# A change to a kernel

A Trainium2 kernel in raw Bass. Each change is traced through the code before it is run; then its result is given, and at the end why.

## The inputs

From the reference program:

~~~python
D_MODEL = 1024
BATCH = 1
SEQ = 256
DEPTH = 2
HEAD_DIM = 64
N_HEADS_A = 8
N_HEADS_B = 8
N_KV_B = 2
GQA_GROUP = N_HEADS_B // N_KV_B
DILATED_BRANCHES = ((128, 1), (512, 4), (2048, 16))
SWA_WINDOW = 128
BLK = 128
ROPE_THETA = 10000.0
D_FF = 3584
N_EXPERTS = 8
TOP_K = 2
RMS_EPS = 1e-5
WIDTH_A = N_HEADS_A * HEAD_DIM
WIDTH_B = N_HEADS_B * HEAD_DIM
KV_WIDTH_B = N_KV_B * HEAD_DIM
MIX_WIDTH = WIDTH_A + WIDTH_B
IN_SIZES = (WIDTH_A, WIDTH_A, WIDTH_A, WIDTH_B, KV_WIDTH_B, KV_WIDTH_B)
IN_WIDTH = sum(IN_SIZES)
IN_SPLITS = tuple(int(c) for c in np.cumsum(IN_SIZES)[:-1])
N_DENSE = (DEPTH + 1) // 2
N_MOE = DEPTH // 2
DEPTH_2 = 1
CTX_LEN = 256
GRID_W = 64
N_HEADS = 8
D_ATTN = N_HEADS * 2 * HEAD_DIM
D_HYENA = D_MODEL
SHORT_CONV = 3
FILTER_EMB = 33
FILTER_ORDER = 64
DECAY_TARGET = 1e-2
FAST_DECAY_PCT = 0.3
SLOW_DECAY_PCT = 1.5
D_FF_2 = 2816
Q_BLOCK = 128
N_MOD = 9
N_PROJ = 3 * D_HYENA + 3 * D_ATTN + 2 * D_MODEL
EPS = 1e-6
_drawn_inputs = setup_inputs
def setup_inputs(seed=0):
    out = dict(first_inputs(seed))
    for name, value in second_inputs(seed + 1).items():
        if name != "x":
            out[name + "_2"] = value
    return out
def setup_inputs(seed=0):
    import zlib
    import numpy as np
    out = dict(_drawn_inputs(seed))
    spreads = {}
    factors = {'mix_norm_a': 3.757,
     'mix_norm_b': 3.913,
     'sinks': 4.783,
     'ffn_norm': 3.191,
     'final_norm': 2.795,
     'b_ada_2': 3.733,
     'norm_g_2': 4.8,
     'hy_conv_b_2': 36.881,
     'filt_b1_2': 4.479,
     'filt_b2_2': 4.377,
     'filt_b3_2': 3.135,
     'filt_freq_2': 8.0,
     'lambda_k1_2': 24.632,
     'subln_g_2': 64.0,
     'lambda_q2_2': 3.835,
     'lambda_k2_2': 6.613}
    for name, (base, spread) in spreads.items():
        noise = np.random.default_rng([zlib.crc32(name.encode()), seed]).standard_normal(out[name].shape)
        drawn = base * np.exp(spread * noise) if base else spread * noise
        out[name] = jnp.asarray(drawn.astype(out[name].dtype))
    for name, factor in factors.items():
        out[name] = (out[name] * factor).astype(out[name].dtype)
    return out
~~~

## The kernel

This version passes the check below. Parts that the changes do not touch are left out, as marked.

~~~python
import math
from contextlib import ExitStack
import numpy as np
import concourse.bass as bass
from concourse import mybir
F32 = mybir.dt.float32
F32R = mybir.dt.float32r
I32 = mybir.dt.int32
U32 = mybir.dt.uint32
ALU = mybir.AluOpType
ACT = mybir.ActivationFunctionType
X = mybir.AxisListType.X
P = 128
SEQ = 256
D = 1024
# ... lines 16 to 21 left out
NE = 8
QKV = 2304
BW = 512
FB = 256
# ... lines 26 to 36 left out
def shape_constants():
# ... lines 38 to 59 left out
    first = {k: v for k, v in parts.items()}
# ... lines 61 to 80 left out
    wt = np.full(L, 2.0)
# ... lines 82 to 100 left out
    def pack(ps):
        at, cols, off = {}, [], 0
        for n, m in ps.items():
# ... lines 104 to 109 left out
def build(nc, t, out, AT1, N1, AT2, N2):
    ctx = ExitStack()
    with ctx:
        def sb(name, shape, dt=F32):
            return ctx.enter_context(nc.sbuf_tensor(name, shape, dt))
        def sem(name):
            return ctx.enter_context(nc.semaphore(name))
# ... lines 117 to 122 left out
        ringB = sb("ringB", [P, 2, FB // P, D])
# ... lines 124 to 161 left out
            n = int(np.prod(shape))
            assert off + n <= AR_N, (off, n)
            v = arena[:, off:off + n]
            if len(shape) == 1:
                return v
            if len(shape) == 2:
                return v.rearrange("p (a b) -> p a b", a=shape[0])
            return v.rearrange("p (a b c) -> p a b c", a=shape[0], b=shape[1])
        vec_row = arow[:, :, :].rearrange("p w n -> p (w n)")
        qkv = ar(0, TILES, QKV)
        qr = ar(4608, TILES, 14 * P)
        qkT = ar(8192, 14, SEQ)
        S = [ar(11776, 4, 384), ar(16896, 4, 384)]
        PT = ar(13312, 4, 384)
        O = ar(14848, TILES, D)
        xgT = ar(0, KC, P)
        ye = ar(1024, D)
        sel = ar(2048, TILES, P)
        selg = ar(2304, TILES, P)
        selgT = ar(2560, TILES, P)
        chosen = ar(2816, TILES, NE)
        KF = ar(0, 5, D)
        c2 = ar(5120, N2)
        H0 = 5120 + N2
        hs, hd, ha = ar(H0, TILES, D), ar(H0 + 2048, TILES, D), ar(H0 + 4096, TILES, D)
        flt = ar(H0 + 6144, 1024)
        decay = ar(H0 + 6144 + 1024, D)
        H0 -= D
        x0T, uT = ar(H0, KC, SEQ), ar(H0 + 2048, KC, SEQ)
        utok = ar(H0 + 4096, TILES, D)
        Y = ar(H0 + 6144, 4, D)
        assert H0 + 6144 + 4096 <= AR_N
        YH = ar(0, TILES, D)
        V2 = ar(2048, 4, D)
        qT2 = ar(6144 + 256, KC, SEQ)
        kT2 = ar(8192 + 256, KC, 2 * SEQ)
        kraw = ar(12288 + 256, 4, D)
        qraw = ar(16384 + 256, TILES, D)
        E2 = ar(12288 + 256, 2, 2, 512)
        PT2 = ar(12288 + 256 + 2048, 2, 512)
        O2 = qraw
        SGh, SGd = ringB[:, 0, :, :], ringB[:, 1, :, :]
        Kc, Vc = gateG[:, 0:2, :], cs
        YD = ar(2048, TILES, D)
        def kv_dst(tt, n, cols):
            return kraw[:, tt, n * BW:n * BW + cols] if n < 2 else V2[:, tt, (n - 2) * BW:(n - 2) * BW + cols]
        def qk_dst(q):
            c, who = q // 3, q % 3
            return qT2[:, c, :] if who == 0 else kT2[:, c, (who - 1) * SEQ:who * SEQ]
        ps = ctx.enter_context(nc.psum_tensor("ps", [P, 8, 512], F32))
        def k1(name):
            o, n = AT1[name]
            return c1[:, o:o + n]
        def k2(name):
            o, n = AT2[name]
            return c2[:, o:o + n]
        ident = k1("ident")
        ones = k1("ones")
        consts_in, vecs_in, x_in, ctx_in, rows_in = (sem(n) for n in ("consts_in", "vecs_in", "x_in", "ctx_in", "rows_in"))
# ... lines 221 to 226 stand in the diff
        row_copied, spread, spread_copied, gain_in, pool_step, mods_ready = (sem(n) for n in ("row_copied", "spread", "spread_copied", "gain_in", "pool_step", "mods_ready"))
        act_step, dve_step = sem("act_step"), sem("dve_step")
        ang_ready, table_ready = sem("ang_ready"), sem("table_ready")
        x_ready = sem("x_ready")
        nrm_std, nrm_xn, nt_tp, nt_act, nt_dve = (sem(n) for n in ("nrm_std", "nrm_xn", "nt_tp", "nt_act", "nt_dve"))
        pj_act, pj_dve = sem("pj_act"), sem("pj_dve")
        silu_done, h_ready, tp_done, hdT_ready, down_done, acc_free = (sem(n) for n in ("silu_done", "h_ready", "tp_done", "hdT_ready", "down_done", "acc_free"))
        A_high, A_split = sem("A_high"), sem("A_split")
        B_high, B_low = sem("B_high"), sem("B_low")
        hd_high = sem("hd_high")
        xs_high, xs_split, xr_high, xr_split, xg_high, xg_split = (sem(n) for n in ("xs_high", "xs_split", "xr_high", "xr_split", "xg_high", "xg_split"))
        gcol_ready = sem("gcol_ready")
        rope_ready, qt_tp, qt_act, qt_dve = (sem(n) for n in ("rope_ready", "qt_tp", "qt_act", "qt_dve"))
        sc_done, nm_ready, e_ready, p_ready = (sem(n) for n in ("sc_done", "nm_ready", "e_ready", "p_ready"))
        pt_done, pt_act, pt_dve, pv_done, o_done = (sem(n) for n in ("pt_done", "pt_act", "pt_dve", "pv_done", "o_done"))
        rt_done, rt_ready, rt_exp = sem("rt_done"), sem("rt_ready"), sem("rt_exp")
        slot_mm, most_ready, col_ready, sel_ready, selg_ready = (sem(n) for n in ("slot_mm", "most_ready", "col_ready", "sel_ready", "selg_ready"))
        gathered, xg_ready, selg_tp, selgT_ready, mixed_back, added = (sem(n) for n in ("gathered", "xg_ready", "selg_tp", "selgT_ready", "mixed_back", "added"))
        f_mm, f_arg, f_sin, f_dec, f_h = (sem(n) for n in ("f_mm", "f_arg", "f_sin", "f_dec", "f_h"))
        k_mm, k_copied, rn_mm = sem("k_mm"), sem("k_copied"), sem("rn_mm")
        z_used, ut_tp, ut_copied, u_mm, y_ready, i_mm, i_used = (sem(n) for n in ("z_used", "ut_tp", "ut_copied", "u_mm", "y_ready", "i_mm", "i_used"))
        lam_ready, sl_sq, sl_std = sem("lam_ready"), sem("sl_sq"), sem("sl_std")
        s2_mm, s2_max, s2_exp, s2_p, s2_tp, s2_pt, s2_pv, s2_o = (sem(n) for n in ("s2_mm", "s2_max", "s2_exp", "s2_p", "s2_tp", "s2_pt", "s2_pv", "s2_o"))
        gates_open = sem("gates_open")
        y_mixed = sem("y_mixed")
        out_done = sem("out_done")
        a, b, s, f, ja, jd, q, xc = 0, 0, 0, 0, 0, 0, 0, 0
        ph = {}
        A_LANDED, TILES_THROUGH, landed, through = [], [], [[0, 0], [0, 0]], 0
        SPLIT = {}
        def take(nb, loads, tiles):
            nonlocal a, through
            for _ in range(nb):
                landed[a % 2][0] += 16 * loads
                A_LANDED.append(landed[a % 2][0])
                through += tiles
                TILES_THROUGH.append(through)
                a += 1
        def proj(name, nb, tiles=2, by="both"):
            nonlocal ja, jd
            ph[name] = dict(a=a, nb=nb, ja=ja, jd=jd, td=through, tiles=tiles, by=by)
            take(nb, 1, tiles)
            ja += {"both": nb * tiles // 2, "act": nb * tiles, "dve": 0}[by]
# ... lines 270 to 276 stand in the diff
            xc += 1 if times == 1 else 0
            b += nb * times
            s += nb * TILES * times
            f += times
        def ada(l):
            ph[f"ada{l}"] = dict(a=a, td=through)
            take(NADA // 2, 1, 1)
        proj("in0", 5)
        ada(0)
        proj("out0", 2, by="dve")
        ffn("dense", NB1)
        proj("in1", 5)
        ada(1)
        proj("out1", 2, by="dve")
        ffn("moe", NB1, NE)
        ffn("ff0c", NB2)
        ffn("ff0x", NB2)
        proj("kvc", 4, by="act")
        ph["z"] = dict(a=a, nb=6, td=through)
        take(6, 1, 4)
        proj("hyo", 2)
        proj("q2", 2)
        proj("kv2", 4)
        proj("gt2", 4, by="act")
        proj("dao", 2, by="dve")
        proj("wo", 2)
        ffn("ff1", NB2)
        NORMS = ["attn0", "mix0", "ffn0", "attn1", "mix1", "ff0c", "ffn1", "ff0x", "mixc", "mixx", "ff1"]
        call = {n: i for i, n in enumerate(NORMS)}
        XR = {n: i + 1 for i, n in enumerate(["out0", "dense", "out1", "moe", "final", "ff0c", "ff0x", "mixer", "ff1"])}
        SQ = {n: i + 1 for i, n in enumerate(["attn0", "mix0", "ffn0", "attn1", "mix1", "ff0c", "ffn1", "final", "ff0x", "ff0c_out", "mixc",
                                              "ff0x_out", "mixx", "wo_out", "ff1", "ff1_out"])}
        COL_OF = {m: j for j, m in enumerate((0, 1, 3, 4, 6, 7))}
        GATE_OF = {2: ((0, 0), (1, 1)), 5: ((2, 0),), 8: ((3, 0),)}
        UNITS = [1 if n // 2 in COL_OF else len(GATE_OF[n // 2]) for n in range(NADA)]
        def units_before(n):
            return sum(UNITS[:n])
        VROWS = (120, 96, 72)
        def qk_bank(c):
            return (2, 3, 0, 1)[c % 4] if c < 8 else 2 + c % 2
        def pairs(eng, nb, first=0, straight=False):
            lo, hi = first // 2, nb // 2
            if straight:
                for n in range(2 * lo, 2 * hi):
                    yield n, n // 2, n % 2
            elif hi - lo > 1:
                with eng.Fori(lo, hi) as i:
                    for u in range(2):
                        yield i * 2 + u, i, u
            elif hi - lo == 1:
                for u in range(2):
                    yield 2 * lo + u, lo, u
            if nb % 2:
                yield nb - 1, nb // 2, 0
        def blocks(eng, nb, body, head=1):
            m = (nb - 1) // 2
            for i in range(head):
                body(i, 0, False)
                body(i, 1, False)
            with eng.Fori(head, m) as i:
# ... lines 337 to 342 left out
        def thru(p, T, e, i, u, tt, back=0):
            return ffn_count(p, T, e, i, u, tt, back) + (p["td"] - p["s"])
        def started(v):
            return not isinstance(v, int) or v > 0
# ... lines 347 to 357 left out
                ins.then_inc(self.sm, 1)
                self.n += 1
                self.eng.wait_ge(self.sm, self.n)
        block = ctx.enter_context(nc.Block())
        @block.sync
        def _(sp):
            w2d = lambda ap: ap.rearrange("(k p) n -> p k n", p=P)
            def half_free(a, h):
                if a - 2 in SPLIT:
                    sp.wait_ge(A_split, 2 * SPLIT[a - 2] + h + 1)
                elif h == 0:
                    sp.wait_ge(A_lo_free, a - 1)
                else:
                    sp.wait_ge(tile_done, TILES_THROUGH[a - 2])
            def load_A(a, n, w, width=BW, first=0):
                v = w2d(w)
                for h in range(2):
                    if a >= 2:
                        half_free(a, h)
                    sl = slice(4 * h, 4 * h + 4)
                    sp.dma_start(ringA[:, a % 2, sl, 0:width], v[:, sl, bass.ds(n * BW + first, width)]).then_inc(A_full[a % 2][h], 16)
            def load_proj(p, w, first=0):
                for n in range(p["nb"]):
                    load_A(p["a"] + n, n, w, first=first)
            def load_ffn(p, wg, wu, wd, e=0):
                nb = p["nb"]
                vd = wd.rearrange("(k p) n -> p k n", p=P)
                def A(n, i, u):
                    a0 = p["a"] + u
                    for h in range(2):
                        if isinstance(i, int) and i == 0 and a0 - 2 not in SPLIT:
                            half_free(a0, h)
                        else:
                            sp.wait_ge(A_split, e * (2 * nb) + i * 4 + (2 * (p["q"] + u) - 3 + h))
                        sl = slice(4 * h, 4 * h + 4)
                        sp.dma_start(ringA[:, a0 % 2, sl, 0:FB], w2d(wg)[:, sl, bass.ds(n * FB, FB)]).then_inc(A_full[a0 % 2][h], 16)
                        sp.dma_start(ringA[:, a0 % 2, sl, FB:BW], w2d(wu)[:, sl, bass.ds(n * FB, FB)]).then_inc(A_full[a0 % 2][h], 16)
                def B(n, i, u):
                    b0 = p["b"] + u
                    v = e * nb + i * 2 + (b0 - 1)
                    if started(v):
                        sp.wait_ge(B_low, v)
                    sp.dma_start(ringB[:, b0 % 2, :, :], vd[:, bass.ds(n * 2, 2), :]).then_inc(B_full[b0 % 2], 16)
                A(0, 0, 0)
                A(1, 0, 1)
                B(0, 0, 0)
                A(2, 1, 0)
                B(1, 0, 1)
                A(3, 1, 1)
                B(2, 1, 0)
                with sp.Fori(2, nb // 2) as i:
                    A(i * 2, i, 0)
                    B(i * 2 - 1, i - 1, 1)
                    A(i * 2 + 1, i, 1)
                    B(i * 2, i, 0)
                m = nb // 2
                if nb % 2:
                    A(nb - 1, m, 0)
                    B(nb - 2, m - 1, 1)
# ... lines 417 to 423 stand in the diff
                    g, up = wg(e), wu(e)
                    for h in range(2):
                        if isinstance(e, int) and isinstance(i, int) and i == 0:
                            half_free(a0, h)
                        else:
                            sp.wait_ge(A_split, e * (2 * nb) + i * 4 + (2 * (p["q"] + u) - 3 + h))
# ... lines 430 to 456 stand in the diff
            for n, r in rows:
                sp.dma_start(vst[at:at + r, 0, :], t[n].rearrange("(r q) -> r q", q=P)).then_inc(vecs_in, 16)
                at += r
            sp.dma_start(vst[0:72, 1, :], t["hy_conv_w_2"].rearrange("(r q) -> r q", q=P)).then_inc(vecs_in, 16)
            sp.dma_start(vst[72:96, 1, :], t["hy_conv_b_2"].rearrange("(r q) -> r q", q=P)).then_inc(vecs_in, 16)
            sp.dma_start(vst[0:72, 2, :], t["b_ada_2"].rearrange("(r q) -> r q", q=P)).then_inc(vecs_in, 16)
            sp.dma_start(c1[:, :], t["const1"]).then_inc(consts_in, 16)
            sp.dma_start(x[:, :, :], t["x"].rearrange("(t p) n -> p t n", p=P)).then_inc(x_in, 16)
            sp.dma_start(posi[:, :], t["positions"].rearrange("(t p) -> p t", p=P), allow_slow_non_contiguous=True).then_inc(x_in, 16)
            for l in range(2):
                wi = t["w_in"][l * D:(l + 1) * D, :]
                p = ph[f"in{l}"]
                for n in range(5):
                    load_A(p["a"] + n, n, wi, FB if n == 4 else BW)
                    if l == 0 and n == 1:
                        sp.dma_start(fnrow[:, :], t["final_norm"].partition_broadcast(P)).then_inc(rows_in, 16)
                        sp.dma_start(sinkr[:, :, :].rearrange("p a b -> p (a b)"), t["sinks"].partition_broadcast(P)).then_inc(rows_in, 16)
                        sp.dma_start(rout[:, :, :], w2d(t["router"])).then_inc(rows_in, 16)
                        sp.dma_start(cs[:, :, :], t["ctx_2"].rearrange("(t p) n -> p t n", p=P)).then_inc(ctx_in, 16)
                for n in range(NADA // 2):
                    load_A(ph[f"ada{l}"]["a"] + n, NADA // 2 * l + n, t["w_ada_2"])
                load_proj(ph[f"out{l}"], t["w_out"][l * D:(l + 1) * D, :])
# ... lines 479 to 485 stand in the diff
            kvc = lambda n: load_A(ph["kvc"]["a"] + n, n % 2, t["w_in_2"], first=(5 if n < 2 else 4) * D)
            kvc(0)
            kvc(1)
            sp.wait_ge(x_ready, XR["ff0x"])
            sp.dma_start(c2[:, :], t["const2"]).then_inc(c2_in, 16)
            sp.dma_start(flt[0:33, 0:64], t["filt_w1_2"]).then_inc(filt_in, 16)
            sp.dma_start(flt[0:64, 64:128], t["filt_w2_2"]).then_inc(filt_in, 16)
            sp.dma_start(flt[0:64, 128:192], t["filt_w3_2"]).then_inc(filt_in, 16)
            for n, nm in enumerate(("filt_b1_2", "filt_b2_2", "filt_b3_2", "filt_freq_2")):
                sp.dma_start(flt[0:64, 192 + n:193 + n], t[nm].rearrange("(p o) -> p o", o=1), allow_slow_non_contiguous=True).then_inc(filt_in, 16)
            kvc(2)
            sp.wait_ge(nt_tp, 8 * (call["mixx"] + 1))
            sp.dma_start(xn[0:64, :, :].rearrange("p a b -> p (a b)"), t["filt_w4_2"]).then_inc(w4_in, 16)
            kvc(3)
            load_proj(ph["z"], t["w_in_2"])
            load_proj(ph["hyo"], t["w_hy_out_2"])
            sp.wait_ge(i_used, KC)
            for n, nm in enumerate(("lambda_q1_2", "lambda_k1_2", "lambda_q2_2", "lambda_k2_2")):
                sp.dma_start(small[:, 64 * n:64 * n + 64], t[nm].partition_broadcast(P)).then_inc(rope2_in, 16)
            sp.dma_start(small[:, 256:384], t["subln_g_2"].partition_broadcast(P)).then_inc(rope2_in, 16)
            o = AT2["cos2"][0]
            sp.dma_start(arena[:, 6144:6400], t["const2"][:, o:o + 256]).then_inc(rope2_in, 16)
            load_proj(ph["q2"], t["w_in_2"], 3 * D)
            load_proj(ph["kv2"], t["w_in_2"], 4 * D)
            load_proj(ph["gt2"], t["w_in_2"], 6 * D)
            load_proj(ph["dao"], t["w_da_out_2"])
            load_proj(ph["wo"], t["w_o_2"])
            sp.wait_ge(y_mixed, 4)
            load_ffn(ph["ff1"], t["w_ff_in_2"][D:2 * D, 0:FF2], t["w_ff_in_2"][D:2 * D, FF2:2 * FF2], t["w_ff_out_2"][FF2:2 * FF2, :])
            sp.wait_ge(x_ready, XR["ff1"])
            sp.dma_start(out.rearrange("(t p) n -> p t n", p=P), x[:, :, :]).then_inc(out_done, 16)
            sp.wait_ge(out_done, 16)
        @block.tensor
        def _(pe):
            mm = nc.tensor.matmul
            tr = nc.tensor.transpose
            def norm(c):
                for k in range(KC):
                    if k == 0:
                        pe.wait_ge(nrm_xn, c + 1)
                    if k >= 2:
                        ev = nt_act if k % 2 == 0 else nt_dve
                        pe.wait_ge(ev, 4 * c + k // 2)
                    for tt in range(TILES):
                        last = tr(ps[:, 2 + k % 2, tt * P:(tt + 1) * P], xn[:, tt, k * P:(k + 1) * P], ident)
                    last.then_inc(nt_tp, 1)
            def norm_ready(c):
                pe.wait_ge(nt_act, 4 * (c + 1))
                pe.wait_ge(nt_dve, 4 * (c + 1))
            def project(p, lhs, bank=lambda u, tt: 4 + 2 * u + tt, last_cols=BW, between=None):
                nb, T = p["nb"], p["tiles"]
                if p["ja"]:
                    pe.wait_ge(pj_act, p["ja"])
                    pe.wait_ge(pj_dve, p["jd"])
                for n, i, u in pairs(pe, nb, straight=not p["ja"]):
                    a0 = p["a"] + u
                    cols = last_cols if nb % 2 and isinstance(n, int) and n == nb - 1 else BW
                    for tt in range(T):
                        if not (isinstance(n, int) and n < 2):
# ... lines 545 to 554 left out
            def feed(p, lhs, T, e=0, ready=None, xsm=None, after=None, head=1, leads=True, drains=True):
# ... lines 556 to 584 left out
                def down(i, u):
                    first = isinstance(i, int) and i == 0 and u == 0
                    for tt in range(T):
# ... lines 588 to 591 left out
                        if tt == 0:
                            pe.wait_ge(B_low, e * nb + i * 2 + (p["b"] + u + 1))
# ... lines 594 to 614 left out
            moe = ph["moe"]
# ... lines 616 to 625 left out
            def scatter(e, tt):
                if tt == 0:
                    pe.wait_ge(selgT_ready, e + 1)
                    pe.wait_ge(acc_free, e + (moe["f"] + 1))
# ... lines 630 to 636 left out
            def expert(e):
# ... lines 638 to 648 left out
                feed(moe, lambda l, tt, k: xgs[:, l, k, :], 1, e, 2 * e + 1, xg_split, after, head=2, leads=first, drains=final)
# ... lines 650 to 788 left out
            with pe.If(pe.value_load(most[0:1, 0:1], min_val=0, max_val=SEQ) < CAP + 1):
                gather(0)
                expert(0)
                with pe.Fori(1, NE - 1) as e:
# ... lines 793 to 796 left out
            with pe.Else():
                with pe.Fori(0, NE - 1) as e:
                    feed(moe, split_stream, 2, e, 1, xr_split)
                feed(moe, split_stream, 2, NE - 1, 1, xr_split)
            feed(ph["ff0c"], split_stream, 2, ready=2 * ph["ff0c"]["xc"] + 1, xsm=xs_split)
            norm(call["ff0x"])
            feed(ph["ff0x"], split_stream, 2, ready=2 * ph["ff0x"]["xc"] + 1, xsm=xs_split)
# ... lines 804 to 955 left out
                for q in range(4):
                    last = tr(ps[:, 2, q * P:(q + 1) * P], E2[:, n % 2, 0, q * P:(q + 1) * P], ident)
                last.then_inc(s2_tp, 1)
                gates_part(n)
                pe.wait_ge(s2_pt, n + 1)
                if n:
                    pe.wait_ge(s2_o, n)
                for q in range(4):
                    last = mm(ps[:, 0, 0:P], PT2[:, n % 2, q * P:(q + 1) * P], (V2 if q < 2 else Vc)[:, q % 2, h * P:(h + 1) * P], start=q == 0, stop=q == 3)
                last.then_inc(s2_pv, 1)
            for c in range(KC):
                if c == 0:
                    pe.wait_ge(sl_std, 2)
                q = 24 + c
                pe.wait_ge(qt_act if q % 2 == 0 else qt_dve, 14 + q // 2)
                for tt in range(TILES):
                    last = tr(ps[:, 2 + q % 2, tt * P:(tt + 1) * P], O2[:, tt, c * P:(c + 1) * P], ident)
                last.then_inc(qt_tp, 1)
            pe.wait_ge(qt_act, 30)
            pe.wait_ge(qt_dve, 30)
            project(ph["dao"], lambda tt, k: hcT[:, k, tt * P:(tt + 1) * P])
            for c in range(KC):
                if c % 4 == 0:
                    pe.wait_ge(y_mixed, c // 2 + 2)
                q = 32 + c
                pe.wait_ge(qt_act if q % 2 == 0 else qt_dve, 14 + q // 2)
                for tt in range(TILES):
                    last = tr(ps[:, 2 + q % 2, tt * P:(tt + 1) * P], YH[:, tt, c * P:(c + 1) * P], ident)
                last.then_inc(qt_tp, 1)
            pe.wait_ge(qt_act, 34)
            pe.wait_ge(qt_dve, 34)
            project(ph["wo"], lambda tt, k: hcT[:, k, tt * P:(tt + 1) * P])
            norm(call["ff1"])
            feed(ph["ff1"], split_stream, 2, ready=2 * ph["ff1"]["xc"] + 1, xsm=xs_split)
        @block.gpsimd
        def _(pool):
            G = nc.gpsimd
            ch = Chain(pool, pool_step)
            pool.wait_ge(vt_copied, 1)
            pool.wait_ge(spread_copied, units_before(NADA))
            for m, j in COL_OF.items():
                last = G.tensor_tensor(modT[:, j, :, :], modT[:, j, :, :], vcol[:, 2, 8 * m:8 * m + 8].unsqueeze(2).broadcast_to([P, KC, 2]), ALU.add)
            ch.done(last)
            for j in range(3):
                for who in range(2):
                    ch.done(G.tensor_scalar(adaS[:, j, who, :], modT[:, 2 * j + 1, :, who], 1.0, None, ALU.add))
                    last = G.tensor_tensor(adaS[:, j, who, :], adaS[:, j, who, :], vcol[:, 0, 48 + 16 * j:56 + 16 * j], ALU.mult)
                ch.done(last)
            pool.sem_inc(mods_ready, 1)
            for w, (gain, bias, rows_, fac) in enumerate(((1, 2, (0, 1), 0.5), (3, 5, (2,), 1.0), (5, 8, (3,), 0.5))):
                pool.dma_start(vec_row, t["b_ada_2"][bias * D:(bias + 1) * D].partition_broadcast(P)).then_inc(gain_in, 16)
                pool.wait_ge(gain_in, 32 * w + 16)
                for g in rows_:
                    ch.done(G.tensor_tensor(gateG[:, g, :], gateG[:, g, :], vec_row, ALU.add))
                pool.dma_start(vec_row, t["norm_g_2"][gain * D:(gain + 1) * D].partition_broadcast(P)).then_inc(gain_in, 16)
                for g in rows_:
                    ch.done(G.tensor_scalar(gateG[:, g, :], gateG[:, g, :], fac, None, ALU.mult))
                pool.wait_ge(gain_in, 32 * w + 32)
# ... lines 1014 to 1019 stand in the diff
            ch = Chain(act, act_step)
            def squares(src, nparts, eps, dst=None):
                n = D // nparts
                for tt in range(TILES):
                    for q in range(nparts):
                        j = tt * nparts + q
                        ch.done(A(xn[:, tt, q * n:(q + 1) * n] if dst is None else dst(tt, q), src(tt)[:, q * n:(q + 1) * n], ACT.Square, accum_out=ss[:, j:j + 1]))
                A(std[:, 0:2 * nparts], ss[:, 0:2 * nparts], ACT.Sqrt, bias=epsc[eps], scale=1.0 / n).then_inc(nrm_std, 1)
            epsc = {1e-5: small[:, 500:501], 1e-6: small[:, 501:502]}
            def norm(c, wait, src, scale, bias=None, dst=None, nparts=1, eps=1e-5, parts=False):
                for sm, v in wait:
                    act.wait_ge(sm, v)
                stats(c, [], src, nparts, eps)
                chunks(c, scale, bias, dst, parts)
            def stats(c, wait, src, nparts=1, eps=1e-5):
                for sm, v in wait:
                    act.wait_ge(sm, v)
                if c:
                    act.wait_ge(nt_tp, 8 * c)
                squares(src, nparts, eps)
            def chunks(c, scale, bias, dst, parts=False):
                for k in range(0, KC, 2):
                    act.wait_ge(nt_tp, 8 * c + k + 1)
                    kw = {} if bias is None else dict(bias=bias(k))
                    A(dst[:, k, :], ps[:, 2 + k % 2, 0:SEQ], ACT.Copy if bias is None else ACT.Identity, scale=scale(k), **kw).then_inc(nt_act, 1)
                    if parts and k % 4 == 2:
                        h = k // 4
                        act.wait_ge(nt_act, 4 * c + 2 * (h + 1))
                        act.wait_ge(nt_dve, 4 * c + 2 * (h + 1))
                        A(xs[:, 0, 4 * h:4 * h + 4, :], dst[:, 4 * h:4 * h + 4, :], ACT.Copy).then_inc(xs_high, 1)
            def copy_out(p, dst, func=ACT.Copy, last_cols=BW, bank=lambda u, tt: 4 + 2 * u + tt, straight=True):
                nb, T = p["nb"], p["tiles"]
                for n, i, u in pairs(act, nb, straight=straight):
                    cols = last_cols if nb % 2 and isinstance(n, int) and n == nb - 1 else BW
                    for tt in range(0, T, 2 if p["by"] == "both" else 1):
                        act.wait_ge(tile_done, i * (2 * T) + (u * T + tt + 1 + p["td"]))
                        A(dst(tt, n, cols), ps[:, bank(u, tt), 0:cols], func).then_inc(pj_act, 1)
            def A_parts(p, e, i, u, h):
                act.wait_ge(A_full[(p["a"] + u) % 2][h], e * (16 * p["nb"]) + i * 32 + A_LANDED[p["a"] + u])
                if h == 0:
                    act.wait_ge(A_lo_free, e * p["nb"] + i * 2 + (p["a"] + u))
                else:
                    act.wait_ge(tile_done, e * (2 * p["nb"]) + i * 4 + TILES_THROUGH[p["a"] + u - 1])
                A(As[:, h, 0, :, :], ringA[:, (p["a"] + u) % 2, 4 * h:4 * h + 4, :], ACT.Copy).then_inc(A_high, 1)
            def x_parts(src, c, high=xs_high):
                act.wait_ge(nt_act, 4 * (c + 1))
                act.wait_ge(nt_dve, 4 * (c + 1))
                for h in range(2):
                    A(xs[:, 0, 4 * h:4 * h + 4, :], src[:, 4 * h:4 * h + 4, :], ACT.Copy).then_inc(high, 1)
            def feed(p, T, e=0, ahead=False, head=1, leads=True, drains=True, before=None, split_rows=None):
                nb = p["nb"]
                def hidden(i, u):
                    for tt in range(T):
                        act.wait_ge(tp_done, ffn_count(p, T, e, i, u, tt))
                        v = ffn_count(p, T, e, i, u, tt, 1)
                        if started(v):
                            act.wait_ge(down_done, v)
                        A(hds[:, tt if T == 2 else u, 0, :, :].rearrange("p a b -> p (a b)"), ps[:, 2 + tt, 0:FB], ACT.Copy).then_inc(hd_high, 2 // T)
                def body(i, u, last):
                    if before and isinstance(i, int):
                        before(2 * i + u)
                    if not (leads and isinstance(i, int) and i == 0 and u == 0):
                        hidden(*((i, 0) if u else (i - 1, 1)))
                    nxt = (i + 1, 0) if u else (i, 1)
                    if not last or ahead:
                        A_parts(p, e, *nxt, 0)
                    if last and split_rows:
                        split_rows(0)
                    for tt in range(T):
                        act.wait_ge(tile_done, thru(p, T, e, i, u, tt))
                        v = ffn_count(p, T, e, i, u, tt, 3 - T)
                        if started(v):
                            act.wait_ge(h_ready, v)
                        A(sg[:, tt if T == 2 else u, :], ps[:, tt if T == 2 else u, 0:FB], ACT.Silu).then_inc(silu_done, 2 // T)
                    if not last or ahead:
                        A_parts(p, e, *nxt, 1)
# ... lines 1096 to 1102 stand in the diff
                    A(Bs[:, :, 0, :], ringB[:, b0 % 2, :, :], ACT.Copy).then_inc(B_high, 1)
                    if last and drains:
                        hidden(i, u)
                blocks(act, nb, body, head)
            def spread_row(n):
                m, half = n // 2, n % 2
                for q in range(UNITS[n]):
                    act.wait_ge(spread, units_before(n) + q + 1)
                    if m in COL_OF:
                        A(modT[:, COL_OF[m], 4 * half:4 * half + 4, :], ps[:, 1, 0:8].rearrange("p (k w) -> p k w", w=2), ACT.Copy).then_inc(spread_copied, 1)
                    else:
                        A(gateG[:, GATE_OF[m][q][0], half * BW:(half + 1) * BW], ps[:, 1, :], ACT.Copy).then_inc(spread_copied, 1)
            def modulation(l, j):
                n = NADA // 2 * l + j
                act.wait_ge(tile_done, ph[f"ada{l}"]["td"] + j + 1)
                if n >= 2:
                    act.wait_ge(spread, units_before(n - 1))
                A(arow[:, n % 2, :], ps[:, 1, :], ACT.Copy).then_inc(row_copied, 1)
            def rows_part(e, h):
                act.wait_ge(xg_ready, 2 * e + (h + 1))
                A(xgs[:, 0, 4 * h:4 * h + 4, :], xgT[:, 4 * h:4 * h + 4, :], ACT.Copy).then_inc(xg_high, 1)
            def keep_y(e):
                act.wait_ge(down_done, e * (2 * NB1) + (ph["moe"]["s"] + 2 * NB1))
                A(ye[:, :], ps[:, 4:6, :].rearrange("p a b -> p (a b)"), ACT.Copy).then_inc(acc_free, 1)
            def expert(e):
                first, final = isinstance(e, int) and e == 0, isinstance(e, int) and e == NE - 1
                def before(n):
                    if n == 1 and not first:
                        keep_y(e - 1)
                    if n == NB1 - 1:
                        act.wait_ge(selg_tp, e + 1)
                        A(selgT[:, :, :].rearrange("p a b -> p (a b)"), ps[:, 3, 0:TILES * P], ACT.Copy).then_inc(selgT_ready, 1)
                feed(ph["moe"], 1, e, True, 2, first, final, before, None if final else lambda h: rows_part(e + 1, h))
                if final:
                    keep_y(e)
            col = lambda r: (lambda k: vcol[:, 0, r + k:r + k + 1])
            act.wait_ge(vt_copied, 1)
            A(cT[:, :, 0:2].rearrange("p k w -> p w k"), vcol[:, 0, 96:112].rearrange("p (w k) -> p w k", w=2), ACT.Silu).then_inc(c_silu, 1)
            act.wait_ge(ang_ready, 1)
            a4 = small[:, 0:128].rearrange("p (t f) -> p t f", t=TILES)
            for tt in range(TILES):
                A(sinT[:, tt, 32:64], a4[:, tt, 0:32], ACT.Sin)
                A(sinT[:, tt, 0:32], a4[:, tt, 0:32], ACT.Sin, scale=-1.0)
                A(cosT[:, tt, 0:32], a4[:, tt, 32:64], ACT.Sin)
                A(cosT[:, tt, 32:64], a4[:, tt, 32:64], ACT.Sin).then_inc(table_ready, 1)
            def mod_cols(j, who):
                return lambda k: adaS[:, j, who, k:k + 1], lambda k: modT[:, 2 * j, k, who:who + 1]
            for l in range(2):
                norm(call[f"attn{l}"], [(x_in, 32)] if l == 0 else [(x_ready, XR["dense"])], lambda tt: x[:, tt, :], col(8 * l), dst=hT)
                copy_out(ph[f"in{l}"], lambda tt, n, cols: qkv[:, tt, n * BW:n * BW + cols], last_cols=FB)
                def heads_out(c):
                    act.wait_ge(qt_tp, 14 * l + c + 1)
                    A(qkT[:, c, :], ps[:, qk_bank(c), 0:SEQ], ACT.Copy).then_inc(qt_act, 1)
                def exponentials(g, js):
                    o = 64 * (g % 2)
                    if js[0] == 0:
                        act.wait_ge(nm_ready, 4 * l + g + 1)
                    for j in js:
                        for tt in range(TILES):
# ... lines 1162 to 1197 left out
                p = ph["dense"] if l == 0 else ph["moe"]
# ... lines 1199 to 1207 left out
            with act.If(act.value_load(most[0:1, 0:1], min_val=0, max_val=SEQ) < CAP + 1):
# ... lines 1209 to 1211 left out
                with act.Fori(1, NE - 1) as e:
                    expert(e)
                expert(NE - 1)
            with act.Else():
                x_parts(hT, call["ffn1"], xr_high)
                with act.Fori(0, NE - 1) as e:
                    feed(ph["moe"], 2, e, True)
                feed(ph["moe"], 2, NE - 1, True)
            act.wait_ge(x_ready, XR["moe"])
# ... lines 1221 to 1235 left out
            def context_out(q):
                n, tt = q // 2, q % 2
                act.wait_ge(tile_done, ph["kvc"]["td"] + q + 1)
# ... lines 1239 to 1285 left out
            for n in range(16):
# ... lines 1287 to 1292 left out
                if n % 2:
                    tile, p = n // 2, ph["gt2"]
                    act.wait_ge(tile_done, p["td"] + tile + 1)
# ... lines 1296 to 1319 left out
        def _(dve):
# ... lines 1321 to 1349 left out
            def copy_out(p, dst, last_cols=BW, bank=lambda u, tt: 4 + 2 * u + tt):
                nb, T = p["nb"], p["tiles"]
                for n, i, u in pairs(dve, nb, straight=True):
                    cols = last_cols if nb % 2 and n == nb - 1 else BW
                    for tt in range(1, T, 2):
                        dve.wait_ge(tile_done, n * T + tt + 1 + p["td"])
                        V.tensor_copy(dst(tt, n, cols), ps[:, bank(u, tt), 0:cols]).then_inc(pj_dve, 1)
            def add_out(p, between):
                for n in range(p["nb"]):
                    for tt in range(TILES):
                        dve.wait_ge(tile_done, 2 * n + tt + 1 + p["td"])
# ... lines 1361 to 1380 left out
            def feed(p, T, e=0, ahead=False, head=1, leads=True, drains=True, after=None, split_rows=None):
# ... lines 1382 to 1388 left out
                def body(i, u, last):
# ... lines 1390 to 1408 left out
                    V.tensor_tensor(Bs[:, :, 1, :], ringB[:, (p["b"] + u) % 2, :, :], f32(Bs[:, :, 0, :]), ALU.subtract).then_inc(B_low, 1)
# ... lines 1410 to 1418 left out
            def one_hot(e, n, gated):
                flat = lambda v: v[:, bass.ds(e, 1), :].rearrange("p o t -> p (o t)")
# ... lines 1421 to 1442 left out
            def expert(e):
# ... lines 1444 to 1456 left out
                feed(ph["moe"], 1, e, True, 2, first, final, after, None if final else lambda h: rows_part(e + 1, h))
# ... lines 1458 to 1487 left out
            def mod_cols(j, who):
                return dict(scale=lambda k: adaS[:, j, who, k:k + 1], bias=lambda k: modT[:, 2 * j, k, who:who + 1])
# ... lines 1490 to 1504 left out
            for l in range(2):
# ... lines 1506 to 1510 left out
                for n in range(5):
                    cols = FB if n == 4 else BW
                    dve.wait_ge(tile_done, p["td"] + 2 * n + 2)
# ... lines 1514 to 1581 left out
                p = ph["dense"] if l == 0 else ph["moe"]
# ... lines 1583 to 1592 left out
            A_parts(ph["moe"], 0, 0, 0, 1)
# ... lines 1594 to 1623 left out
            p = ph["moe"]
            gcol = small[:, 340:342]
            with dve.If(dve.value_load(most[0:1, 0:1], min_val=0, max_val=SEQ) < CAP + 1):
# ... lines 1627 to 1631 left out
                with dve.Fori(1, NE - 1) as e:
# ... lines 1633 to 1637 left out
            with dve.Else():
                def all_tokens(e):
                    feed(p, 2, e, True)
                    dve.wait_ge(acc_free, e + 1)
                    V.tensor_copy(gcol, gates[:, bass.ds(e, 1), :].rearrange("p o t -> p (o t)")).then_inc(gcol_ready, 1)
# ... lines 1643 to 1647 left out
                with dve.Fori(0, NE - 1) as e:
# ... lines 1649 to 1652 left out
            x_parts(hcT, ph["ff0c"]["xc"])
# ... lines 1654 to 1661 left out
            chunks(call["ff0x"], dst=hT, parts=ph["ff0x"]["xc"], **mod_cols(0, 0))
# ... lines 1663 to 1697 left out
            for c in range(24):
                bk = ps[:, 4 + c % 4, :]
                dst = x0T[:, c, :] if c < 8 else uT[:, c - 8, :] if c < 16 else xn[:, 0, 0:SEQ]
                dve.wait_ge(tile_done, ph["z"]["td"] + c + 1)
# ... lines 1702 to 1795 left out
            for n in range(2):
                for tt in range(TILES):
                    c = slice(n * BW, (n + 1) * BW)
                    dve.wait_ge(tile_done, p["td"] + 2 * n + tt + 1)
# ... lines 1800 to 1808 left out
            norm(call["ff1"], "ff1", x, dst=hT, parts=ph["ff1"]["xc"], **mod_cols(2, 0))
# ... lines 1810 to 1812 left out
LAYOUT = {
    "x": (SEQ, D), "positions": (SEQ,), "attn_norm": (-1,), "w_in": (2 * D, QKV), "mix_norm_a": (-1,), "mix_norm_b": (-1,),
    "sinks": (-1,), "w_out": (2 * D, D), "ffn_norm": (-1,), "dense_w_gate": (D, FF), "dense_w_up": (D, FF), "dense_w_down": (FF, D),
    "router": (D, NE), "moe_w_gate": (NE, D, FF), "moe_w_up": (NE, D, FF), "moe_w_down": (NE, FF, D), "final_norm": (D,),
# ... lines 1817 to 1822 left out
def kernel(**inputs):
# ... lines 1824 to 1827 left out
    arrays = {n: np.ascontiguousarray(inputs[n]).reshape(s) for n, s in LAYOUT.items()}
    arrays["const1"], arrays["const2"] = const1, const2
    t = {n: nc.dram_tensor(f"in_{n}", a.shape, mybir.dt.from_np(a.dtype), kind="ExternalInput").ap() for n, a in arrays.items()}
    out = nc.dram_tensor("out", (SEQ, D), F32, kind="ExternalOutput").ap()
    build(nc, t, out, at1, const1.shape[1], at2, const2.shape[1])
    r = run(nc, [{f"in_{n}": a for n, a in arrays.items()}], core_ids=[0])
    return r.results[0]["out"].reshape(1, SEQ, D)
~~~

## The check

Each version is built for the chip and then run in the instruction-level simulator with its race detector on. The run must end, and the outputs must be finite and agree with the reference within bounds. A version can fail by a data race, a semaphore race, a deadlock, NaN or inf, wrong values, a read of memory that it has not written, or a refusal by the build. The simulator fills memory that was never written with NaN and refuses most reads of bytes that still belong to an earlier tile.

## Change 1, to the kernel above

~~~diff
--- before.py
+++ after.py
@@ -221,6 +221,7 @@
         c2_in, w4_in, filt_in, rope2_in = (sem(n) for n in ("c2_in", "w4_in", "filt_in", "rope2_in"))
         A_full = [[sem(f"A_full{s}{h}") for h in range(2)] for s in range(2)]
         B_full = [sem(f"B_full{s}") for s in range(2)]
+        B_soft = [sem(f"B_soft{s}") for s in range(2)]
         A_lo_free = sem("A_lo_free")
         tile_done = sem("tile_done")
         vt_done, vt_copied, c_silu = sem("vt_done"), sem("vt_copied"), sem("c_silu")
@@ -270,7 +271,7 @@
             jd += {"both": nb * tiles // 2, "dve": nb * tiles, "act": 0}[by]
         def ffn(name, nb, times=1):
             nonlocal b, s, f, q, xc
-            ph[name] = dict(a=a, b=b, s=s, f=f, nb=nb, td=through, q=q, xc=xc)
+            ph[name] = dict(a=a, b=b, s=s, f=f, full=B_soft if name == "moe" else B_full, fb=sum(v["nb"] for n_, v in ph.items() if "full" in v and n_ != "moe") if name != "moe" else 0, nb=nb, td=through, q=q, xc=xc)
             SPLIT.update((a + n, q + n) for n in range(nb * times))
             take(nb * times, 2, TILES)
             q += nb * times
@@ -417,7 +418,7 @@
                     B(nb - 1, m, 0)
                 else:
                     B(nb - 1, m - 1, 1)
-            def load_experts(p, wg, wu, wd):
+            def load_experts(p, wg, wu):
                 nb = p["nb"]
                 def A(e, i, u):
                     n, a0 = i * 2 + u, p["a"] + u
@@ -430,27 +431,16 @@
                         sl = slice(4 * h, 4 * h + 4)
                         sp.dma_start(ringA[:, a0 % 2, sl, 0:FB], w2d(g)[:, sl, bass.ds(n * FB, FB)]).then_inc(A_full[a0 % 2][h], 16)
                         sp.dma_start(ringA[:, a0 % 2, sl, FB:BW], w2d(up)[:, sl, bass.ds(n * FB, FB)]).then_inc(A_full[a0 % 2][h], 16)
-                def B(e, i, u):
-                    n, b0 = i * 2 + u, p["b"] + u
-                    v = e * nb + i * 2 + (b0 - 1)
-                    if started(v):
-                        sp.wait_ge(B_low, v)
-                    sp.dma_start(ringB[:, b0 % 2, :, :], wd(e).rearrange("(k p) n -> p k n", p=P)[:, bass.ds(n * 2, 2), :]).then_inc(B_full[b0 % 2], 16)
                 def rest(e):
                     A(e, 0, 1)
-                    B(e, 0, 0)
                     with sp.Fori(1, nb // 2) as i:
                         A(e, i, 0)
-                        B(e, i - 1, 1)
                         A(e, i, 1)
-                        B(e, i, 0)
                 A(0, 0, 0)
                 rest(0)
                 with sp.Fori(1, NE) as e:
                     A(e, 0, 0)
-                    B(e - 1, nb // 2 - 1, 1)
                     rest(e)
-                B(NE - 1, nb // 2 - 1, 1)
             rows = [("attn_norm", 16), ("ffn_norm", 16), ("mix_norm_a", 8), ("mix_norm_b", 8), ("norm_g_2", 48),
                     ("c_2", 8), ("c_ctx_2", 8), ("hy_bias_2", 8)]
             at = 0
@@ -479,7 +469,7 @@
                 if l == 0:
                     load_ffn(ph["dense"], t["dense_w_gate"], t["dense_w_up"], t["dense_w_down"])
             one = lambda w: lambda e: w[bass.ds(e, 1), :, :].rearrange("o k n -> (o k) n")
-            load_experts(ph["moe"], one(t["moe_w_gate"]), one(t["moe_w_up"]), one(t["moe_w_down"]))
+            load_experts(ph["moe"], one(t["moe_w_gate"]), one(t["moe_w_up"]))
             g0 = t["w_ff_in_2"][0:D, 0:FF2], t["w_ff_in_2"][0:D, FF2:2 * FF2], t["w_ff_out_2"][0:FF2, :]
             load_ffn(ph["ff0c"], *g0)
             load_ffn(ph["ff0x"], *g0)
@@ -1014,6 +1004,21 @@
                 for g in rows_:
                     ch.done(G.tensor_tensor(gateG[:, g, :], gateG[:, g, :], vec_row, ALU.mult))
                 pool.sem_inc(mods_ready, 1)
+            def load_down(e):
+                p, nb = ph["moe"], ph["moe"]["nb"]
+                wd = t["moe_w_down"][bass.ds(e, 1), :, :].rearrange("o k n -> (o k) n").rearrange("(k p) n -> p k n", p=P)
+                def B(i, u):
+                    n, b0 = i * 2 + u, p["b"] + u
+                    pool.wait_ge(B_low, e * nb + i * 2 + (b0 - 1))
+                    pool.dma_start(ringB[:, b0 % 2, :, :], wd[:, bass.ds(n * 2, 2), :]).then_inc(B_soft[b0 % 2], 16)
+                B(0, 0)
+                B(0, 1)
+                with pool.Fori(1, nb // 2) as i:
+                    B(i, 0)
+                    B(i, 1)
+            load_down(0)
+            with pool.Fori(1, NE) as e:
+                load_down(e)
         @block.scalar
         def _(act):
             A = nc.scalar.activation
@@ -1096,7 +1101,7 @@
                     if last and split_rows:
                         split_rows(1)
                     b0 = p["b"] + u
-                    act.wait_ge(B_full[b0 % 2], e * (8 * nb) + i * 16 + 16 * (b0 // 2 + 1))
+                    act.wait_ge(p["full"][b0 % 2], e * (8 * nb) + i * 16 + 16 * (p["fb"] // 2 + 1))
                     v = ffn_count(p, 2, e, i, u, 1, 1)
                     if started(v):
                         act.wait_ge(down_done, v)
~~~

### Trace

1. The diff, hunk by hunk.
 - New semaphores `B_soft0` and `B_soft1`.
 - `ffn` stores `full` (the semaphore pair to wait on) and `fb` (a count of earlier non-moe blocks).
 - `load_experts` loses `wd`, its `B` and every call of `B`, which were DMAs into `ringB` waiting on `B_low`.
 - The call drops the `moe_w_down` argument.
 - The gpsimd block gains `load_down`, which writes `ringB[:, b0 % 2]`, waits on `B_low` and increments `B_soft[b0 % 2]` by 16.
 - The scalar `feed` waits on `p["full"][b0 % 2]` for a value built from `p["fb"] // 2 + 1` in place of `b0 // 2 + 1`.

2. Constants. The moe and dense phases have `NB1` = 3584/256 = 14 blocks, and the later phases have `NB2` = 2816/256 = 11. `b` advances by `nb * times`, so dense has b=0, moe 14, ff0c 14+112=126, ff0x 137, ff1 148. `fb` is evaluated before the new entry is stored: dense 0, moe 0 (forced), ff0c 14, ff0x 25, ff1 36. Proj entries have no `"full"` key, so they are skipped. 112 is even, so `b` and `fb` have equal parity in each phase.

3. Does Pool fill the moe slots in the right order? `load_down(0)`: `B(0, 0)` waits `B_low` >= 13 and writes slot 14 % 2 = 0. `B(0, 1)` waits 14 and writes slot 1. In the middle, i=3, u=0 waits 6+13=19. The last trip, e=7, i=6, u=1, waits 98+12+14=124 and writes slot 1 with block 125. Block g waits for `B_low` >= g-1, meaning block g-2, the former tenant of the slot, has been subtracted by the vector engine. That is the condition the removed code used. The write-after-read is closed by `pool.wait_ge(B_low, ...)`.

4. Does the scalar wait match in moe? Each expert puts 7 blocks in a slot, which is 112 = 8*14 increments. The wait is `e * (8 * nb) + i * 16 + 16`: 16 at first, 112 at e=0, i=6, 128 at e=1, i=0, and 896 = 56*16 at the end. For both u it equals the number of fills. One DMA per slot is in flight, because the next one waits for consumption. The counts match exactly.

5. Can Pool arrive late for ever? Its earlier waits are on `vt_copied`, `spread_copied` for all `NADA` units, and its own `gain_in` and chain. Both `ada` phases are issued before moe (`ada(1)` precedes `ffn("moe", ...)`), so nothing there needs a moe result. SP no longer waits on `B_low` in moe; its `A` still waits on `A_split`, which does not depend on SP's removed loads. No cycle appears in the printed lines.

6. Is the new DMA legal? Source and destination are both F32, with no cast or transpose. The source view `moe_w_down[bass.ds(e, 1)]` is the one that `one` built. The Trainium skill's DMA page allows plain copies from GpSimd, and each completes with 16 on its semaphore. Its stall behind two-port vector modes costs time only.

7. Handover back to SP in ff0c: block 126 waits `B_low` >= 125, so block 124, written by Pool, has been consumed; the scalar engine had waited on `B_soft`. Block 127 waits 126. Two queues write `ringB`, but each fill is ordered after the earlier tenant.

8. The scalar wait in the other phases. Dense: fb=0, both slots start at 16. ff0c: 14 earlier blocks put 7 fills in each slot; the wait is 16*(7+1)=128 for the first trip of either slot, which is the eighth fill. ff1: 36 earlier blocks, 18 per slot, and the wait is 16*19=304, the nineteenth fill. These agree.

9. ff0x is the odd case: b=137, fb=25. The 25 earlier blocks went 13 to slot 0 (dense 7, ff0c 6) and 12 to slot 1. With u=0, b0=137, slot 1: required 16*13=208, waited 16*(25//2+1)=208, correct. With u=1, b0=138, slot 0: required 16*14=224. The old line used `b0 // 2`, which contains u and steps from 68 to 69 here. The new line uses `p["fb"] // 2` without u, so it waits 16*13=208. That value was reached by the last ff0c block, long before.

10. Could something else order this read? The scalar instruction `A(Bs[:, :, 0, :], ringB[:, b0 % 2, :, :], ACT.Copy)` reads slot 0 in body(0, 1). SP's DMA for block 138 waits `B_low` >= 137 and then writes slot 0, incrementing `B_full[0]` from 208 to 224. The scalar waits nearby are `A_full` for other DMAs, `A_lo_free`, `tile_done`, `tp_done`, `h_ready` and `down_done`; all come from engines or from other loads, and none follows completion of this DMA. SP issues A(2, 1, 0) before it and A(3, 1, 1) after it, and up to this read the scalar engine's `A_full` waits reach no further than A(2, 1, 0).

11. Does the vector read rescue it? Its subtract of `ringB` comes after lines left out; the printed part shows no wait on a B load. In any case it reads `f32(Bs[:, :, 0, :])`, so it follows the scalar copy and cannot order it.

12. Further trips: i=1, u=1 waits 224 while block 140 needs 240; i=4, u=1 waits 272 against 288. Each u=1 trip of ff0x is one fill short, so the read and the DMA write of slot 0 have no edge between them. If the DMA lags, old weights are multiplied in. Later, fills 138 and 140 could also be in flight on `B_full[0]` together.

13. Weighing: the Pool transfer itself closes in steps 3 to 7. The lost u in the odd phase leaves a scalar read of `ringB` slot 0 unordered with SP's DMA write on every schedule; wrong values would need actual lag, and the overlap of fills comes only afterwards. The forecast is a data race on `ringB` in ff0x.

Verdict before the run: it fails with a data race (chance of passing: 5 in 100).

### Result

The version failed with a data race.

~~~text
RaceCondition: Single-core race (core 0)
READ(ringB) without proper synchronization with prior op WRITE(ringB) that updates B_full0 to 224, but this READ only waited on B_full0 >= 208. The prior op is SDMA packets on HWDGE queue of SP (qSPDynamicHW) engines 0,1,2,3,4,5,6,7,8,9,10,11,12,13,14,15 (#668 on engine 0).
Prior Instruction I-606 :  SP DMACopy wait:S[B_low]>=137 out=[dt.float32@ringB_set:[[4096, 128], [1024, 2], [1, 1024]]] in=[dt.float32@in_w_ff_out_2_set+262144:[[1024, 128], [131072, 2], [1, 1024]]] queue=qSPDynamicHW mode=Copy oob_is_err=True cce_op=AluOpType.bypass single_packet=False ant_dge_precooked=True  update:S[B_full0]+=16
Current Instruction I-10090 : ACT Activation wait:S[down_done]>=276 out=[dt.float32r@Bs_set:[[4096, 128], [2048, 2], [1, 1024]]] in=[dt.float32@ringB_set:[[4096, 128], [1, 2048]], 0, 1, 0] func=ActivationFunctionType.Copy  update:S[B_high]++1
~~~

## Trying a fix

Step 9 found it: I-10090, the u=1 copy from `ringB` in ff0x, waits `B_full0` >= 208 because `p["fb"] // 2` drops `u`, while I-606, block 138's load, raises it to 224. The repair must count `u` before halving.

~~~diff
--- before.py
+++ after.py
@@ -1102,5 +1102,5 @@
                         split_rows(1)
                     b0 = p["b"] + u
-                    act.wait_ge(p["full"][b0 % 2], e * (8 * nb) + i * 16 + 16 * (p["fb"] // 2 + 1))
+                    act.wait_ge(p["full"][b0 % 2], e * (8 * nb) + i * 16 + 16 * ((p["fb"] + u) // 2 + 1))
                     v = ffn_count(p, 2, e, i, u, 1, 1)
                     if started(v):
~~~

With `fb` 25, the ff0x waits start at 208 for u=0 and 224 for u=1, matching blocks 137 and 138. The even values 0, 14 and 36 give the same waits as before, so dense, moe, ff0c and ff1 keep their counts. Parity of `b` and `fb` agrees, so the slot is right. The remaining risk is a later fault, in ff0x or ff1, hidden by the stop; the moe loads were already passed without a report. Chance of passing: 94 in 100.

The patched version passed the check.

The run confirms that counting `u` before halving closes the report and that the check finds no later fault behind it; the patched version was not run on a chip. The patch cures the fault: the copy now waits for its own fill. Only the odd start of `ff0x` changes its counts. Pool still loads the expert down weights, so nothing of the change is given up, and no other printed wait uses `fb`.

## Why change 1 failed

The rule comes from the code: where nothing else orders the copy after its fill, its wait must reach the count that its own block's fill brings to that slot's semaphore. The original kernel was protected by `b0 // 2`, which contains `u`. The missing order comes from the message. The Trainium skill's DMA page says data has landed only once the full increment has arrived, so a chip could also split stale or partly written down-projection weights (not run).

The trace in hindsight. Step 9 decided it, with the exact counts that the message prints; steps 10 and 11 looked for another ordering edge. Recounted: starts 126, 137 and 148, the moe slot counts up to 896, and the shortfalls 224 against 240 and 272 against 288 all hold. One clause of step 5 does not hold as written.

That clause says that `A_split` does not depend on the removed loads. In `feed` the scalar engine waits for block n's down-projection fill before `A_parts` makes the high parts of block n + 2, so later splits do come after those fills, which are now Pool's. Step 5's conclusion of no cycle stands in the simulator: each wait in `load_down` is on `B_low` of earlier blocks, and the patched version ran to its end. The vector lines that raise `A_split`, and those that step 11 needed for the vector wait, are left out.

The overlap of fills in step 12 was not reported. It is absent from the patched version: block 140's DMA waits `B_low` >= 139, which follows the copy of block 138, itself now after 224.

To carry over. When a wait count on alternating slots is rebased from a global block index to a count of the blocks that use one pair of semaphores, evaluate it for each unrolled position in a phase that starts on an odd count, where halving must happen after the position is added.
